# A change to a kernel

A Trainium2 kernel in raw Bass. Each change is traced through the code before it is run; then its result is given, and at the end why.

## The inputs

From the reference program:

~~~python
D_MODEL = 2048
BATCH = 1
SEQ = 256
DEPTH = 1
CTX_LEN = 256
GRID_W = 64
MIX_WIDTH = D_MODEL
HYENA_WIDTH = MIX_WIDTH // 2
HYENA_GROUPS = 8
HYENA_PROJ = 3 * HYENA_WIDTH
FILTER_BANDS = 16
FILTER_EMB = 1 + 2 * FILTER_BANDS
FILTER_HIDDEN = 64
FILTER_TARGET = 1e-2
FILTER_FAST_PCT = 0.3
FILTER_SLOW_PCT = 1.5
GLA_HEADS = 8
GLA_DV = (MIX_WIDTH - HYENA_WIDTH) // GLA_HEADS
GLA_DK = GLA_DV // 2
GLA_QK = GLA_HEADS * GLA_DK
GLA_V = GLA_HEADS * GLA_DV
GLA_RANK = 16
GLA_GATE_TAU = 16.0
GLA_CHUNK = 64
GLA_STATE_COLS = GLA_QK + GLA_V + 2 * GLA_RANK
GLA_PROJ = GLA_STATE_COLS + GLA_QK + GLA_V
IN_WIDTH = HYENA_PROJ + GLA_PROJ
D_FF = 5632
NORM_EPS = 1e-6
kernel_name = 'hybrid_hyena_gla_dit_block'
_drawn_inputs = setup_inputs
def setup_inputs(seed: int = 0) -> dict:
    key = jax.random.key(seed)
    ks = jax.random.split(key, 28)
    def nrm(k, shape, scale):
        return jax.random.normal(k, shape, jnp.float32) * scale
    d = D_MODEL
    return {
        'x': nrm(ks[0], (BATCH, SEQ, d), 1.0),
        'c': nrm(ks[1], (BATCH, d), 1.0),
        'ctx': nrm(ks[2], (BATCH, CTX_LEN, d), 1.0),
        'c_ctx': nrm(ks[3], (d,), 1.0),
        'w_mod': nrm(ks[4], (DEPTH, d, 6 * d), 0.5 * d ** -0.5),
        'b_mod': nrm(ks[5], (DEPTH, 6 * d), 0.02),
        'g_attn': 1.0 + nrm(ks[6], (DEPTH, d), 0.02),
        'w_in': nrm(ks[7], (DEPTH, d, IN_WIDTH), d ** -0.5),
        'hy_conv': nrm(ks[8], (DEPTH, 3, HYENA_PROJ), 3 ** -0.5),
        'hy_w1': nrm(ks[9], (DEPTH, FILTER_EMB, FILTER_HIDDEN), FILTER_EMB ** -0.5),
        'hy_b1': nrm(ks[10], (DEPTH, FILTER_HIDDEN), 0.1),
        'hy_freq': 1.0 + nrm(ks[11], (DEPTH, FILTER_HIDDEN), 0.02),
        'hy_w2': nrm(ks[12], (DEPTH, FILTER_HIDDEN, FILTER_HIDDEN), FILTER_HIDDEN ** -0.5),
        'hy_b2': nrm(ks[13], (DEPTH, FILTER_HIDDEN), 0.1),
        'hy_w3': nrm(ks[14], (DEPTH, FILTER_HIDDEN, 2 * HYENA_WIDTH), FILTER_HIDDEN ** -0.5),
        'hy_bias': nrm(ks[15], (DEPTH, HYENA_WIDTH), 0.5),
        'hy_out_g': 1.0 + nrm(ks[16], (DEPTH, HYENA_WIDTH), 0.02),
        'gla_wg_f': nrm(ks[17], (DEPTH, GLA_RANK, GLA_QK), GLA_RANK ** -0.5),
        'gla_bg_f': nrm(ks[18], (DEPTH, GLA_QK), 0.1),
        'gla_wg_b': nrm(ks[19], (DEPTH, GLA_RANK, GLA_QK), GLA_RANK ** -0.5),
        'gla_bg_b': nrm(ks[20], (DEPTH, GLA_QK), 0.1),
        'gla_out_g': 1.0 + nrm(ks[21], (DEPTH, GLA_DV), 0.02),
        'w_out': nrm(ks[22], (DEPTH, MIX_WIDTH, d), MIX_WIDTH ** -0.5),
        'g_ffn': 1.0 + nrm(ks[23], (DEPTH, d), 0.02),
        'ffn_w_up': nrm(ks[24], (DEPTH, d, 2 * D_FF), d ** -0.5),
        'ffn_conv': nrm(ks[25], (DEPTH, 3, 3, D_FF), 9 ** -0.5),
        'ffn_w_down': nrm(ks[26], (DEPTH, D_FF, d), D_FF ** -0.5),
        'g_final': 1.0 + nrm(ks[27], (d,), 0.02),
    }
def setup_inputs(seed=0):
    import zlib
    import numpy as np
    out = dict(_drawn_inputs(seed))
    spreads = {}
    factors = {'c_ctx': 3.357,
     'g_attn': 5.981,
     'hy_freq': 8.0,
     'hy_out_g': 8.0,
     'gla_wg_f': 3.255,
     'gla_bg_f': 8.0,
     'gla_wg_b': 2.834,
     'gla_bg_b': 8.0,
     'gla_out_g': 8.0,
     'g_ffn': 8.0,
     'g_final': 2.827}
    for name, (base, spread) in spreads.items():
        noise = np.random.default_rng([zlib.crc32(name.encode()), seed]).standard_normal(out[name].shape)
        drawn = base * np.exp(spread * noise) if base else spread * noise
        out[name] = jnp.asarray(drawn.astype(out[name].dtype))
    for name, factor in factors.items():
        out[name] = (out[name] * factor).astype(out[name].dtype)
    return out
~~~

## The kernel

This version passes the check below. Parts that the changes do not touch are left out, as marked.

~~~python
from contextlib import ExitStack
import numpy as np
import concourse.bass as bass
from concourse import mybir
ALU = mybir.AluOpType
ACT = mybir.ActivationFunctionType
AXX = mybir.AxisListType.X
F32 = mybir.dt.float32
F32R = mybir.dt.float32r
I32 = mybir.dt.int32
P = 128
D = 2048
T = 256
KT = D // P
HYW = 1024
HEADS, DK, DV, CH = 8, 64, 128, 64
RANK = 16
FF = 5632
FT = FF // P
EPS = 1e-6
GRID_W = 64
NB, BANDS, HID = 33, 16, 64
# ... lines 23 to 34 left out
G_R, G_Q, G_KV, G_G = 12, 13, 15, 18
NGRP = 22
RING = 6
QA, QB = 0, 16
def quad_of(G):
    if G < G_KV:
        return QB + G
    if G < G_G:
        return QB + G_KV + 2 * (G - G_KV)
    return QB + G_KV + 6 + (G - G_G)
QC = quad_of(NGRP - 1) + 1
QD = QC + 8
QE = QD + 2 * (FT // 2)
QEND = QE + 22
NUP = FT // 2
NGATE = KT
V_C, V_CC, V_GA, V_GF, V_HB, V_HG, V_GG, V_FR, V_B1, V_B2 = 0, 16, 32, 48, 64, 72, 80, 81, 82, 83
V_BM, V_HC, V_FC = 84, 180, 252
NV = V_FC + 9 * FT
# ... lines 54 to 77 left out
    def wait(self, back=0):
        self.eng.wait_ge(self.sem, self.base + self.n - back)
def build(nc, a, out):
    with ExitStack() as ctx:
# ... lines 82 to 87 left out
        hx_hi = at("hx_hi", 48, [P, KT, T], F32R)
# ... lines 89 to 93 left out
        vec = at("vec", 128, [P, NV])
# ... lines 95 to 99 left out
        ss = at("ss", 131.75, [P, 8])
        rs = at("rs", 131.875, [P, 4])
        ss3 = at("ss3", 132, [P, 8])
        eps = at("eps", 132.125, [P, 1])
        con = at("con", 132.25, [P, 10, P])
        mask = at("mask", 137.25, [P, 2, CH], I32)
        sel = at("sel", 137.75, [4, 2])
        xtok = at("xtok", 48, [P, 2, D])
        ctok = at("ctok", 64, [P, 2, D])
        cvec = at("cvec", 80, [P, KT, P], F32R)
        w3 = at("w3", 88, [HID, 2 * HYW])
        diag = at("diag", 88, [P, 4, P])
        decay = at("decay", 96, [P, 2, HYW])
        pack = at("pack", 104, [P, 7, P])
        fwd_a = at("fwd_a", 108, [P, 2, 512])
        taps = at("taps", 112, [P, 2, 2 * HYW])
        xn = at("xn", 138, [P, KT, T])
        cn = at("cn", 154, [P, KT, T])
        junk = at("junk", 138, [P, D])
        hsum = at("hsum", 170, [P, 2, HYW])
        hdif = at("hdif", 178, [P, 2, HYW])
# ... lines 121 to 126 left out
        sr = at("sr", 194, [HID, T])
        h1 = at("h1", 195, [HID, T])
        h2 = at("h2", 196, [HID, T])
        fwd = at("fwd", 138, [P, 2, 512])
# ... lines 131 to 142 left out
        kre = at("kre", 190, [P, 2, HYW])
        kim = at("kim", 198, [P, 2, HYW])
# ... lines 145 to 176 left out
        graw = at("graw", 16, [P, D])
# ... lines 178 to 180 left out
        gfb = at("gfb", 64, [P, D])
        gfin = at("gfin", 72, [P, D])
        dr = at("dr", 198, [P, 2, 2, 512])
        ft_ = at("ft_", 124, [P, 2, 512])
        ps = ctx.enter_context(nc.psum_tensor("ps", [P, 8, 512], F32))
        names = """conds ident_in packed consts_in cload xload ctxload fload wload3 tables raw0 raw1 raw2 raw3 raw4 raw5 hi_ready lo_dve lo_pool pe_done
            mod_in0 mod_in1 mod_used gate_in gate_scale gate_used act_own dve_own pool_own
            vt_ps cond_sb vt_sb sc_done cv_hi cv_zero cv_ready rows_ps rows_sb col_ps
            sq_done rstd_done diag_ready xn_ps xn_act xn_dve
            f1_ps f1_arg f1_sb f2_ps f2_arg f2_sb h3_ps h3_sb row0 sd_done kf_ps kf_sb
            gx_ready hx_f32 hx_pool hx_hi_ready hx_ready hc_hi_ready hc_ready grp_ps mid_tap hy_evac z_done zt_ps zt_sb dft_ps cplx y_ps y2_done
            y3_done hsq_done hms_ps hln gln hrt_done hy_f32 hy_hi hy_mix r_evac q_evac kv_act kv_dve g_evac red_ps red_sb
            wg_zero wg_in rT_ready rT_one la_ps la_exp la_done cum_ps exps pairs_in kdc u_ps sc_set states o_ps gsq_done gms_ps grt_done g_f32 g_prod g_hi g_mix scm_zero
            x_again ga_bias ga_ps ga_ready wo_ps wo_evac xm_done ssm rstd2 dg2 xt_ps h2_f32 h2_hi h2_ready
            ap_zero cw_now a_evac conv_done silu_done act_f32 act_h act_ready
            gfin_in gf_bias gf_ps gf_ready dn_ps dn_evac dn_sum ssf rstd3 rinv rsum dn_mul xg epsok fin0 fin1 out_done""".split()
        S = {n: ctx.enter_context(nc.semaphore(n)) for n in names}
        RAW = [S[f"raw{i}"] for i in range(RING)]
        MOD = [S["mod_in0"], S["mod_in1"]]
        w_mod, w_in, w_out = a["w_mod"][0], a["w_in"][0], a["w_out"][0]
        w_up, w_down, b_mod = a["ffn_w_up"][0], a["ffn_w_down"][0], a["b_mod"][0]
        def piece(w, k0, kn, c0, cn):
            cols = slice(c0, c0 + cn) if isinstance(c0, int) else bass.ds(c0, cn)
            return w[k0 * P:(k0 + kn) * P, cols].rearrange("(t p) c -> p t c", p=P)
        def ident(n=P):
# ... lines 206 to 213 stand in the diff
                n = 4 * q + l
                return slot_of(n), len(earlier(n)) + 1
# ... lines 216 to 224 left out
        def round_sub(act, q, l, n=1024):
            r, count = place(q, l)
            act.wait_ge(RAW[r], count * 16)
            act.activation(hi[:, r, 0:n], raw[:, r, 0:n], ACT.Copy).then_inc(S["hi_ready"], 1)
        def rest_sub(eng, q, l, n=1024):
            r, _ = place(q, l)
            eng.wait_ge(S["hi_ready"], (q + l // 4) * 4 + l % 4 + 1)
            eng.tensor_tensor(lo[:, r, 0:n], raw[:, r, 0:n], hi[:, r, 0:n].bitcast(F32), ALU.subtract)\
                .then_inc(S["lo_dve" if l % 4 < 3 else "lo_pool"], 1)
# ... lines 234 to 264 left out
        def _(sp):
            def row(v, n):
                return v.rearrange("(a n) -> a n", n=n)
            def a_sub(l):
                load_sub(sp, QA, l, piece(w_mod, 2 * (l % 8), 2, 512 * (l // 8), 512), 2, 512)
            tables = a["con"].rearrange("p (k n) -> p k n", k=10)
            sp.dma_start(con[:, K_ID, :], tables[:, K_ID, :]).then_inc(S["ident_in"], 16)
# ... lines 272 to 313 stand in the diff
                    load_sub(sp, quad_of(G), s, src, kn, cn)
                    for m in MODS[G, s]:
                        if m >= 2:
                            sp.wait_ge(S["mod_used"], m - 1)
# ... lines 318 to 329 left out
            for l in range(32):
                load_sub(sp, QC, l, piece(w_out, 2 * (l % 8), 2, 512 * (l // 8), 512), 2, 512)
                if l == 5:
# ... lines 333 to 346 stand in the diff
                g, s = divmod(l, 22)
                load_sub(sp, QE, l, piece(w_down, 2 * s, 2, 512 * g, 512), 2, 512)
                if l == 1:
                    sp.wait_ge(S["pe_done"], 4 * QE)
                    sp.dma_start(gfb[:, :], b_mod[5 * D:6 * D].partition_broadcast(P)).then_inc(S["gf_bias"], 16)
# ... lines 352 to 357 left out
        def _(pe):
# ... lines 359 to 380 left out
            def tok_sub(q, l, s, last, tiles):
# ... lines 382 to 393 left out
                mm.then_inc(S["pe_done"], 1)
# ... lines 395 to 440 stand in the diff
                    src = (xtok, ctok)[j // 2]
                    mm = pe.matmul(ps[:, 4 + t % 4, P * j:P * j + P], src[:, j % 2, P * t:P * t + P], diag[:, j, :],
                                   start=True, stop=True)
                mm.then_inc(S["xn_ps"], 1)
# ... lines 445 to 451 stand in the diff
                mm.then_inc(S["col_ps"], 1)
            for g in range(8):
                for s in range(8):
# ... lines 455 to 469 left out
                                       stop=(s == 7 and k == 1))
# ... lines 471 to 504 stand in the diff
                if h == 0:
                    pe.wait_ge(S["xn_act"], KT)
                    pe.wait_ge(S["xn_dve"], KT)
                else:
                    pe.wait_ge(S["y2_done"], 4 * h)
# ... lines 510 to 798 left out
        def _(act):
            def f(o, i, fn, sem, **kw):
                act.activation(o, i, fn, **kw).then_inc(S[sem], 1)
            act.wait_ge(S["cond_sb"], 1)
            f(sc[:, :, :], vec[:, 0:32].rearrange("p (a b) -> p a b", a=2), ACT.Silu, "sc_done")
            act.wait_ge(S["sc_done"], 1)
            act.wait_ge(S["cv_zero"], 1)
            for j in range(2):
                f(cvec[:, :, 2 * j], sc[:, j, :], ACT.Copy, "cv_hi")
            def turn_evac(t):
# ... lines 809 to 851 stand in the diff
                half, col, jg = HY[G]
                dst = {C_V: bv, C_X1: bx1, C_X0: bx0}[col]
                if half == 0:
                    act.wait_ge(S["hx_ready"], KT // 2)
# ... lines 856 to 865 left out
                for jj in range(2):
                    tile = col // P + 4 * half + 2 * jg + jj
                    f(dst[:, 2 * jg + jj, :], ps[:, 2 * (G % 2) + jj, 0:T], ACT.Copy, "mid_tap",
                      scale=vec[:, V_HC + 24 + tile:V_HC + 25 + tile])
# ... lines 870 to 906 left out
            def gla(slot):
# ... lines 908 to 930 left out
                if slot - 1 in PROD:
                    p = PROD[slot - 1]
                    act.wait_ge(S["g_prod"], p + 1)
# ... lines 934 to 948 stand in the diff
                        hy_mid(G - 1)
# ... lines 950 to 968 left out
            for g in range(4):
                for s in range(8):
                    round_sub(act, QC + 2 * g, s)
                    if g == 0:
# ... lines 973 to 978 stand in the diff
            for j in range(8):
                act.wait_ge(S["h2_f32"], 2 * j + 2)
                f(hx_hi[:, 2 * j:2 * j + 2, :], h2f[:, j % 2, :, :], ACT.Copy, "h2_hi")
            def silu_of(i):
                act.wait_ge(S["conv_done"], i + 1)
                f(cv[:, :, :], cv[:, :, :], ACT.Silu, "silu_done")
            def act_hi_of(i):
                act.wait_ge(S["act_f32"], i + 1)
# ... lines 987 to 993 stand in the diff
                            act.wait_ge(S["conv_done"], i)
# ... lines 995 to 1033 left out
        def _(dve):
            own = Own(dve, S["dve_own"])
            def sg_(ins, sem):
                ins.then_inc(S[sem], 1)
# ... lines 1038 to 1045 left out
                    sg_(dve.tensor_scalar(dst, src, sc[:, 0, k:k + 1], None, ALU.mult), "mod_used")
                else:
                    dve.wait_ge(S["mod_used"], m)
                    sg_(dve.scalar_tensor_tensor(dst, src, sc[:, 0, k:k + 1], dst, ALU.mult, ALU.add), "mod_used")
            sg_(dve.memset(eps[:, :], EPS), "epsok")
            dve.wait_ge(S["vt_ps"], 1)
            sg_(dve.tensor_copy(vec[:, 0:32], ps[:, 3, 0:32]), "cond_sb")
# ... lines 1053 to 1056 left out
            def sine_arg(src, b, sem):
                own(dve.tensor_scalar(sa[:, :], src, vec[0:HID, b:b + 1], vec[0:HID, V_FR:V_FR + 1], ALU.add, ALU.mult))
                own.wait()
                own(dve.tensor_scalar(sk[:, :], sa[:, :], 1.0 / (2 * np.pi), 12582912.0, ALU.mult, ALU.add))
                own.wait()
                own(dve.tensor_scalar(sk[:, :], sk[:, :], 12582912.0, None, ALU.subtract))
                own.wait()
                own(dve.scalar_tensor_tensor(sr[:, :], sk[:, :], -6.28125, sa[:, :], ALU.mult, ALU.add))
                own.wait()
                own(dve.scalar_tensor_tensor(sr[:, :], sk[:, :], 6.28125 - 2 * np.pi, sr[:, :], ALU.mult, ALU.add))
                own.wait()
                sg_(dve.tensor_scalar(sr[:, :], sr[:, :], 3.1415925, -3.1415925, ALU.min, ALU.max), sem)
            def turn_evac(t):
                dve.wait_ge(S["xn_ps"], t + 1)
                sg_(dve.tensor_copy(xn[:, t, :], ps[:, 4 + t % 4, 0:T]), "xn_dve")
                sg_(dve.tensor_copy(cn[:, t, :], ps[:, 4 + t % 4, T:2 * T]), "xn_dve")
            def rows_out(g):
                dve.wait_ge(S["pe_done"], 8 * (g + 1))
# ... lines 1075 to 1117 stand in the diff
            for j in range(2):
                sg_(dve.scalar_tensor_tensor(gx[:, j, :], mcol[:, j, 16:32], 1.0, vec[:, V_GA:V_GA + 16], ALU.add, ALU.mult),
                    "gx_ready")
            dve.wait_ge(S["gx_ready"], 4)
# ... lines 1122 to 1142 left out
                    sg_(dve.tensor_tensor(m2[:, 0:8], ps[:, 2, 256:264], vec[:, V_BM + 48:V_BM + 56], ALU.add), "red_sb")
# ... lines 1144 to 1176 left out
                        sg_(dve.tensor_tensor(yf[:, 3, :], yf[:, 3, :], t0, ALU.add), "cplx")
# ... lines 1178 to 1257 left out
            for G in range(NGRP):
                for s in range(subs_of(G)):
# ... lines 1260 to 1266 stand in the diff
                    if 1 <= G <= G_R and s == 2:
                        hy_sides(G - 1)
# ... lines 1269 to 1278 left out
                        sg_(dve.tensor_scalar(qt[:, 2 * j:2 * j + 2, :], ps[:, b:b + 2, 0:T], DK ** -0.5, None, ALU.mult), "q_evac")
# ... lines 1280 to 1309 left out
            for g in range(4):
                for s in range(8):
# ... lines 1312 to 1315 left out
                    if (g, s) == (0, 7):
                        dve.wait_ge(S["ga_ps"], 1)
                        dve.wait_ge(S["ga_bias"], 16)
# ... lines 1319 to 1324 stand in the diff
            dve.wait_ge(S["rstd2"], 1)
            own(dve.reciprocal(rs[:, 0:2], rs[:, 0:2]))
            own.wait()
            for t in range(2):
                sg_(dve.tensor_scalar(dg[:, t, :], ident(), rs[:, t:t + 1], None, ALU.mult), "dg2")
# ... lines 1330 to 1350 left out
                sg_(dve.tensor_tensor(a32[:, :, :], ps[:, 2:4, 0:T], cv[:, :, :], ALU.mult), "act_f32")
# ... lines 1352 to 1378 left out
            def gate_piece(i):
                dve.wait_ge(S["gate_used"], i)
                sg_(dve.tensor_copy(gsc[:, :], sc[:, 0, bass.ds(i - 1, 1)]), "gate_scale")
                dve.wait_ge(S["gate_scale"], i)
                dve.wait_ge(S["gate_in"], i * 16)
# ... lines 1384 to 1390 stand in the diff
                        gate_of(i - 1)
                    if s == 4 and not first:
# ... lines 1393 to 1409 left out
                    eng.tensor_tensor(xm[:, t, cs], xm[:, t, cs], gfin[:, cs], ALU.mult).then_inc(S["xg"], 1)
            def dn_out(g):
                if g < 2:
                    dve.wait_ge(S["dn_evac"], 2 * g + 2)
                    src = lambda t: dr[:, g, t, :]
                else:
                    dve.wait_ge(S["pe_done"], 4 * QE + 22 * (g + 1))
                    src = lambda t: ps[:, 2 * (g % 2) + t, :]
# ... lines 1418 to 1424 left out
                    sg_(dve.tensor_tensor(gfb[:, :], ps[:, 4:8, :].rearrange("p a b -> p (a b)"), gfb[:, :], ALU.add), "gf_ready")
# ... lines 1426 to 1430 left out
            sg_(dve.tensor_reduce(rs[:, 2:4], ss3[:, :].rearrange("p (t g) -> p t g", t=2), AXX, ALU.add), "rsum")
# ... lines 1432 to 1435 left out
            sg_(dve.tensor_scalar(xm[:, 1, :], xm[:, 1, :], rs[:, 3:4], None, ALU.mult), "fin1")
        @block.gpsimd
        def _(pool):
            def sg_(ins, sem):
# ... lines 1440 to 1455 stand in the diff
                    pool.wait_ge(S["hy_evac"], 20 if h else 8)
                    sg_(pool.tensor_tensor(bv[:, :, :], bv[:, :, :], bx1[:, :, :], ALU.mult), "z_done")
                if step == 1:
                    pool.wait_ge(S["y2_done"], 4 * (h + 1))
                    pool.wait_ge(S["hy_evac"], 24 if h else 12)
                    sg_(pool.tensor_tensor(bv[:, :, :], bv[:, :, :], bx0[:, :, :], ALU.mult), "y3_done")
# ... lines 1462 to 1465 left out
            def gla(slot):
# ... lines 1467 to 1473 left out
                if slot - 1 in PROD:
                    p = PROD[slot - 1]
                    pool.wait_ge(S["g_hi"], p + 1)
                    sg_(pool.tensor_tensor(gm_lo[:, 2 * p:2 * p + 2, :], sg[:, 2 * p:2 * p + 2, :],
# ... lines 1478 to 1489 stand in the diff
                    if (G, s) == (G_R, 3):
                        pool.wait_ge(S["cplx"], 2)
# ... lines 1492 to 1497 left out
            for g in range(4):
                for s in range(8):
                    if s % 4 == 3:
# ... lines 1501 to 1511 stand in the diff
                rest_sub(pool, QE, l)
                if l in (51, 59, 79):
# ... lines 1514 to 1518 left out
                        sg_(pool.tensor_tensor(xm[:, t, cs], xm[:, t, cs], gfin[:, cs], ALU.mult), "xg")
def constants():
# ... lines 1521 to 1524 left out
    con = np.zeros((P, 10, P), np.float32)
# ... lines 1526 to 1553 left out
        "con": con.reshape(P, -1), "mask": np.tile(m, (1, 2)), "sel": np.array([[1, 0], [1, 0], [0, 1], [0, 1]], np.float32),
        "fwd": tiles(fw), "inv": tiles(iv), "decay": tiles(dec), "zfeat": np.ascontiguousarray(z.T, np.float32),
# ... lines 1556 to 1572 left out
~~~

## The check

Each version is built for the chip and then run in the instruction-level simulator with its race detector on. The run must end, and the outputs must be finite and agree with the reference within bounds. A version can fail by a data race, a semaphore race, a deadlock, NaN or inf, wrong values, a read of memory that it has not written, or a refusal by the build. The simulator fills memory that was never written with NaN and refuses most reads of bytes that still belong to an earlier tile.

## Change 1, to the kernel above

~~~diff
--- before.py
+++ after.py
@@ -206,8 +206,7 @@
             return con[0:n, K_ID, 0:n]
         def u_slot(d, c):
             return (5, {(0, 0): 0, (0, 2): 1, (1, 2): 2}[d, c]) if c % 2 == 0 else (6, {(0, 1): 0, (1, 1): 1, (1, 3): 2}[d, c])
-        TURNS = [(4, 5), (4, 7), (5, 1), (5, 3), (5, 5), (5, 7), (6, 1), (6, 3)]
-        EVACS = [(4, 7), (5, 1), (5, 3), (5, 5), (5, 7), (6, 1), (6, 3), (6, 5)]
+        L_OUT, L_SPEC, L_NYQ, L_TURN, LAG = 10, 23, 39, 41, 3
         block = ctx.enter_context(nc.Block())
         def place(q, l):
             if isinstance(q, int):
@@ -272,42 +271,44 @@
             sp.wait_ge(S["row0"], 1)
             for r0, v in ((V_C, a["c"][0]), (V_CC, a["c_ctx"])):
                 sp.dma_start(pack[r0:r0 + 16, 0, :], row(v, P)).then_inc(S["conds"], 16)
-            for l in range(3):
-                a_sub(l)
+            a_sub(0)
+            a_sub(1)
             for r0, v in ((V_GA, a["g_attn"][0]), (V_GF, a["g_ffn"][0]), (V_HB, a["hy_bias"][0]),
                           (V_HG, a["hy_out_g"][0]), (V_GG, a["gla_out_g"][0])):
                 n = v.shape[0] // P
                 sp.dma_start(pack[r0:r0 + n, 0, :], row(v, P)).then_inc(S["packed"], 16)
-            a_sub(3)
+            a_sub(2)
             for r0, v in ((V_FR, a["hy_freq"]), (V_B1, a["hy_b1"]), (V_B2, a["hy_b2"])):
                 sp.dma_start(pack[r0:r0 + 1, 0, 0:HID], v).then_inc(S["packed"], 16)
-            sp.dma_start(pack[0:96, 1, :], row(b_mod, P)).then_inc(S["packed"], 16)
-            a_sub(4)
-            sp.dma_start(pack[0:72, 2, :], a["hy_conv"][0].rearrange("k (a n) -> (k a) n", n=P)).then_inc(S["packed"], 16)
-            fc = a["ffn_conv"][0].rearrange("y x (a n) -> (y x a) n", n=P)
-            for i in range(4):
-                sp.dma_start(pack[0:99, 3 + i, :], fc[99 * i:99 * i + 99, :]).then_inc(S["packed"], 16)
-            a_sub(5)
+            a_sub(3)
             sp.dma_start(zf[:, :], a["zfeat"]).then_inc(S["fload"], 16)
             sp.dma_start(w1[:, :], a["hy_w1"][0]).then_inc(S["fload"], 16)
             sp.dma_start(w2[:, :], a["hy_w2"][0]).then_inc(S["fload"], 16)
-            sp.dma_start(mask[:, :, :], a["mask"].rearrange("p (t c) -> p t c", t=2)).then_inc(S["cload"], 16)
             sp.dma_start(sel[:, :], a["sel"]).then_inc(S["cload"], 16)
-            sp.dma_start(con[:, 1:10, :], tables[:, 1:10, :]).then_inc(S["consts_in"], 16)
-            a_sub(6)
-            sp.dma_start(w3[:, :], a["hy_w3"][0]).then_inc(S["wload3"], 16)
-            sp.dma_start(decay[:, :, :], a["decay"].rearrange("p (t c) -> p t c", t=2)).then_inc(S["wload3"], 16)
-            for l in range(7, 10):
+            fc = a["ffn_conv"][0].rearrange("y x (a n) -> (y x a) n", n=P)
+            for l in range(4, 64):
                 a_sub(l)
-            sp.dma_start(xtok[:, :, :], a["x"][0].rearrange("(t p) c -> p t c", p=P)).then_inc(S["xload"], 16)
-            for l in range(10, 13):
-                a_sub(l)
-            sp.dma_start(ctok[:, :, :], a["ctx"][0].rearrange("(t p) c -> p t c", p=P)).then_inc(S["ctxload"], 16)
-            for l in range(13, 16):
-                a_sub(l)
-            sp.dma_start(fwd_a[:, :, :], a["fwd"].rearrange("p (t c) -> p t c", t=2)).then_inc(S["wload3"], 16)
-            for l in range(16, 64):
-                a_sub(l)
+                if l == 6:
+                    sp.dma_start(w3[:, :], a["hy_w3"][0]).then_inc(S["wload3"], 16)
+                if l == 9:
+                    sp.dma_start(decay[:, :, :], a["decay"].rearrange("p (t c) -> p t c", t=2)).then_inc(S["wload3"], 16)
+                if l == 13:
+                    sp.dma_start(pack[0:96, 1, :], row(b_mod, P)).then_inc(S["packed"], 16)
+                    sp.dma_start(pack[0:72, 2, :], a["hy_conv"][0].rearrange("k (a n) -> (k a) n", n=P)).then_inc(S["packed"], 16)
+                if 14 <= l < 18:
+                    i = l - 14
+                    sp.dma_start(pack[0:99, 3 + i, :], fc[99 * i:99 * i + 99, :]).then_inc(S["packed"], 16)
+                if l == 19:
+                    sp.dma_start(fwd_a[:, :, :], a["fwd"].rearrange("p (t c) -> p t c", t=2)).then_inc(S["wload3"], 16)
+                if l in (23, 26):
+                    t = (l - 23) // 3
+                    sp.dma_start(xtok[:, t, :], a["x"][0][P * t:P * t + P]).then_inc(S["xload"], 16)
+                if l in (29, 32):
+                    t = (l - 29) // 3
+                    sp.dma_start(ctok[:, t, :], a["ctx"][0][P * t:P * t + P]).then_inc(S["ctxload"], 16)
+                if l == 36:
+                    sp.dma_start(con[:, 1:10, :], tables[:, 1:10, :]).then_inc(S["consts_in"], 16)
+                    sp.dma_start(mask[:, :, :], a["mask"].rearrange("p (t c) -> p t c", t=2)).then_inc(S["cload"], 16)
             for G in range(NGRP):
                 for s in range(subs_of(G)):
                     src, kn, cn = sub_src(G, s)
@@ -333,14 +334,15 @@
                     sp.wait_ge(S["o_ps"], 4)
                     sp.dma_start(xm[:, :, :], a["x"][0].rearrange("(t p) c -> p t c", p=P)).then_inc(S["x_again"], 16)
                     sp.dma_start(gab[:, :], b_mod[2 * D:3 * D].partition_broadcast(P)).then_inc(S["ga_bias"], 16)
-            def up_loads(i):
+            def up_loads(i, gate=False):
                 for s in range(8):
+                    if s == 3 and gate:
+                        sp.wait_ge(S["gate_used"], i)
+                        sp.dma_start(graw[:, :], w_mod[bass.ds(i * P - P, P), 5 * D:6 * D]).then_inc(S["gate_in"], 16)
                     load_sub(sp, QD + i * 2, s, piece(w_up, 4 * (s % 4), 4, i * 256 + FF * (s // 4), 256), 4, 256)
             up_loads(0)
             with sp.Fori(1, NGATE + 1) as i:
-                sp.wait_ge(S["gate_used"], i)
-                sp.dma_start(graw[:, :], w_mod[bass.ds(i * P - P, P), 5 * D:6 * D]).then_inc(S["gate_in"], 16)
-                up_loads(i)
+                up_loads(i, gate=True)
             with sp.Fori(NGATE + 1, NUP) as i:
                 up_loads(i)
             for l in range(88):
@@ -395,46 +397,51 @@
             pe.wait_ge(S["ident_in"], 16)
             pe.wait_ge(S["conds"], 32)
             pe.transpose(ps[:, 3, 0:32], pack[0:32, 0, :], ident(32)).then_inc(S["vt_ps"], 1)
-            def turn_vectors():
-                pe.wait_ge(S["packed"], 14 * 16)
-                pe.wait_ge(S["cond_sb"], 1)
-                for i, (n, c0) in enumerate(((84, V_C), (96, V_BM), (72, V_HC))):
+            def turn_vectors(part):
+                if part == 0:
+                    pe.wait_ge(S["cond_sb"], 1)
+                else:
+                    pe.wait_ge(S["vt_sb"], part)
+                pe.wait_ge(S["packed"], (8, 12, 14)[part] * 16)
+                for i, n, c0 in (((0, 84, V_C),), ((1, 96, V_BM), (2, 72, V_HC), (3, 99, V_FC), (4, 99, V_FC + 99)),
+                                 ((5, 99, 0), (6, 99, 99)))[part]:
                     pe.transpose(ps[:, 3, c0:c0 + n], pack[0:n, i, :], ident(n)).then_inc(S["vt_ps"], 1)
-                for i in range(4):
-                    pe.transpose(ps[:, 4, 99 * i:99 * i + 99], pack[0:99, 3 + i, :], ident(99)).then_inc(S["vt_ps"], 1)
             def filter_hidden(w, x, sem, bank):
                 pe.matmul(ps[0:HID, bank, 0:T], w, x, start=True, stop=True).then_inc(sem, 1)
-            def filter_out(j0):
-                for j in range(j0, j0 + 4):
-                    if j >= 4:
-                        pe.wait_ge(S["h3_sb"], j - 3)
-                    t, c = divmod(j, 4)
-                    pe.matmul(ps[:, 4 + j % 4, :], h2[:, P * t:P * t + P], w3[:, 512 * c:512 * c + 512],
-                              start=True, stop=True).then_inc(S["h3_ps"], 1)
-            def spectrum(part):
-                src = (hsum, hdif)[part]
-                pe.wait_ge(S["wload3"], 48)
-                for j in range(4):
-                    n = 4 * part + j
-                    f, c = divmod(j, 2)
+            def filter_out(j):
+                if j == 0:
+                    pe.wait_ge(S["f2_sb"], 1)
+                    pe.wait_ge(S["wload3"], 16)
+                if j >= 4:
+                    pe.wait_ge(S["h3_sb"], j - 3)
+                t, c = divmod(j, 4)
+                pe.matmul(ps[:, 4 + j % 4, :], h2[:, P * t:P * t + P], w3[:, 512 * c:512 * c + 512],
+                          start=True, stop=True).then_inc(S["h3_ps"], 1)
+            def spectrum(n, t):
+                part, j = divmod(n, 4)
+                f, c = divmod(j, 2)
+                if t == 0:
+                    if n == 0:
+                        pe.wait_ge(S["wload3"], 48)
+                        pe.wait_ge(S["h3_sb"], 8)
                     if n >= 4:
                         pe.wait_ge(S["kf_sb"], n - 3)
-                    else:
-                        pe.wait_ge(S["h3_sb"], 8)
-                    for t in range(2):
-                        mm = pe.matmul(ps[:, 4 + j, :], fwd_a[:, t, 256 * part + P * f:256 * part + P * f + P],
-                                       src[:, t, 512 * c:512 * c + 512], start=(t == 0), stop=(t == 1))
+                    pe.wait_ge(S["sd_done"], part + 1)
+                mm = pe.matmul(ps[:, 4 + j, :], fwd_a[:, t, 256 * part + P * f:256 * part + P * f + P],
+                               (hsum, hdif)[part][:, t, 512 * c:512 * c + 512], start=(t == 0), stop=(t == 1))
+                if t == 1:
                     mm.then_inc(S["kf_ps"], 1)
-            def nyquist():
-                for c in range(2):
-                    pe.wait_ge(S["kf_sb"], 5 + c)
-                    for t in range(2):
-                        mm = pe.matmul(ps[0:1, 4 + c, :], fwd_a[:, t, 256:257], hsum[:, t, 512 * c:512 * c + 512],
-                                       start=(t == 0), stop=(t == 1))
-                    mm.then_inc(S["kf_ps"], 1)
+            def nyquist(c):
+                pe.wait_ge(S["kf_sb"], 5 + c)
+                for t in range(2):
+                    mm = pe.matmul(ps[0:1, 4 + c, :], fwd_a[:, t, 256:257], hsum[:, t, 512 * c:512 * c + 512],
+                                   start=(t == 0), stop=(t == 1))
+                mm.then_inc(S["kf_ps"], 1)
             def norm_turn(t):
+                if t == 0:
+                    pe.wait_ge(S["diag_ready"], 4)
                 if t < 4:
-                    pe.wait_ge(S["kf_sb"], 10)
+                    pe.wait_ge(S["kf_sb"], 10 if t < 2 else 5 + t)
                 else:
                     pe.wait_ge(S[("xn_act", "xn_dve")[t % 2]], 2 * ((t - 4) // 2 + 1))
                 for j in range(4):
@@ -445,7 +452,7 @@
             def rows_to_cols(g):
                 pe.wait_ge(S["rows_sb"], g + 1)
                 if g == 0:
-                    pe.wait_ge(S["cload"], 32)
+                    pe.wait_ge(S["cload"], 16)
                 for c in range(4):
                     mm = pe.matmul(ps[:, 2, 2 * (4 * g + c):2 * (4 * g + c) + 2], rows4[:, g % 2, P * c:P * c + P],
                                    sel[:, :], start=True, stop=True)
@@ -471,34 +478,22 @@
                     mm.then_inc(S["pe_done"], 1)
                     if g >= 1 and s == 5:
                         rows_to_cols(g - 1)
-                    if (g, s) == (0, 2):
-                        turn_vectors()
-                    if (g, s) == (0, 5):
+                    if l in (2, 21, 25):
+                        turn_vectors((2, 21, 25).index(l))
+                    if l == 4:
                         pe.wait_ge(S["fload"], 48)
-                        pe.wait_ge(S["vt_sb"], 2)
                         filter_hidden(w1[:, :], zf[:, :], S["f1_ps"], 5)
-                    if (g, s) == (1, 1):
+                    if l == 7:
                         pe.wait_ge(S["f1_sb"], 1)
                         filter_hidden(w2[:, :], h1[:, :], S["f2_ps"], 6)
-                    if (g, s) == (1, 5):
-                        pe.wait_ge(S["f2_sb"], 1)
-                        pe.wait_ge(S["wload3"], 32)
-                        filter_out(0)
-                    if (g, s) == (2, 1):
-                        filter_out(4)
-                    if (g, s) == (3, 4):
-                        pe.wait_ge(S["sd_done"], 1)
-                        spectrum(0)
-                    if (g, s) == (4, 0):
-                        pe.wait_ge(S["sd_done"], 2)
-                        spectrum(1)
-                    if (g, s) == (4, 3):
-                        nyquist()
-                    if (g, s) in TURNS:
-                        if (g, s) == TURNS[0]:
-                            pe.wait_ge(S["diag_ready"], 4)
-                        for t in range(2):
-                            norm_turn(2 * TURNS.index((g, s)) + t)
+                    if L_OUT <= l < L_OUT + 8:
+                        filter_out(l - L_OUT)
+                    if L_SPEC <= l < L_SPEC + 16:
+                        spectrum(*divmod(l - L_SPEC, 2))
+                    if L_NYQ <= l < L_NYQ + 2:
+                        nyquist(l - L_NYQ)
+                    if L_TURN <= l < L_TURN + KT:
+                        norm_turn(l - L_TURN)
             rows_to_cols(7)
             def turn_z(h):
                 pe.wait_ge(S["z_done"], h + 1)
@@ -809,43 +804,39 @@
                 act.wait_ge(S["xn_ps"], t + 1)
                 f(xn[:, t, :], ps[:, 4 + t % 4, 0:T], ACT.Copy, "xn_act")
                 f(cn[:, t, :], ps[:, 4 + t % 4, T:2 * T], ACT.Copy, "xn_act")
-            SQUARES = [(1, 6), (2, 0), (2, 3), (2, 5)]
             def square_in(j):
-                act.wait_ge(S["xload" if j < 2 else "ctxload"], 16)
+                act.wait_ge(S["xload" if j < 2 else "ctxload"], 16 * (j % 2 + 1))
                 if j:
                     act.wait_ge(S["sq_done"], j)
                 act.activation(junk[:, :], (xtok, ctok)[j // 2][:, j % 2, :], ACT.Square, accum_out=ss[:, j:j + 1])\
                     .then_inc(S["sq_done"], 1)
-            for g in range(8):
-                for s in range(8):
-                    round_sub(act, QA, 8 * g + s)
-                    if (g, s) == (1, 0):
-                        act.wait_ge(S["f1_arg"], 1)
-                        f(h1[:, :], sr[:, :], ACT.Sin, "f1_sb")
-                    if (g, s) == (1, 4):
-                        act.wait_ge(S["f2_arg"], 1)
-                        f(h2[:, :], sr[:, :], ACT.Sin, "f2_sb")
-                    if (g, s) in SQUARES:
-                        square_in(SQUARES.index((g, s)))
-                    if (g, s) == (2, 6):
-                        act.wait_ge(S["sq_done"], 4)
-                        act.wait_ge(S["epsok"], 1)
-                        f(rs[:, 0:4], ss[:, 0:4], ACT.Sqrt, "rstd_done", scale=1.0 / D, bias=eps[:, 0:1])
-                    for part, at_ in ((0, (3, 6)), (1, (4, 2))):
-                        if (g, s) == at_:
-                            for j in range(4):
-                                act.wait_ge(S["kf_ps"], 4 * part + j + 1)
-                                if part == 0 and j == 0:
-                                    act.wait_ge(S["h3_ps"], 8)
-                                f((kre, kim)[part][:, j // 2, 512 * (j % 2):512 * (j % 2) + 512], ps[:, 4 + j, :],
-                                  ACT.Copy, "kf_sb")
-                    if (g, s) == (4, 5):
-                        for c in range(2):
-                            act.wait_ge(S["kf_ps"], 9 + c)
-                            act.wait_ge(S["kf_sb"], 8)
-                            f(kim[0:1, 0, 512 * c:512 * c + 512], ps[0:1, 4 + c, :], ACT.Copy, "kf_sb")
-                    if (g, s) in EVACS:
-                        turn_evac(2 * EVACS.index((g, s)))
+            for l in range(64):
+                round_sub(act, QA, l)
+                if l == 6:
+                    act.wait_ge(S["f1_arg"], 1)
+                    f(h1[:, :], sr[:, :], ACT.Sin, "f1_sb")
+                if l == 9:
+                    act.wait_ge(S["f2_arg"], 1)
+                    f(h2[:, :], sr[:, :], ACT.Sin, "f2_sb")
+                if l in (28, 31, 34, 37):
+                    square_in((l - 28) // 3)
+                if l == 38:
+                    act.wait_ge(S["sq_done"], 4)
+                    act.wait_ge(S["epsok"], 1)
+                    f(rs[:, 0:4], ss[:, 0:4], ACT.Sqrt, "rstd_done", scale=1.0 / D, bias=eps[:, 0:1])
+                n, odd = divmod(l - LAG - L_SPEC, 2)
+                if odd and 0 <= n < 8:
+                    part, j = divmod(n, 4)
+                    act.wait_ge(S["kf_ps"], n + 1)
+                    f((kre, kim)[part][:, j // 2, 512 * (j % 2):512 * (j % 2) + 512], ps[:, 4 + j, :], ACT.Copy, "kf_sb")
+                c = l - LAG - L_NYQ
+                if 0 <= c < 2:
+                    act.wait_ge(S["kf_ps"], 9 + c)
+                    act.wait_ge(S["kf_sb"], 8)
+                    f(kim[0:1, 0, 512 * c:512 * c + 512], ps[0:1, 4 + c, :], ACT.Copy, "kf_sb")
+                t = l - LAG - L_TURN
+                if 0 <= t < KT and t % 2 == 0:
+                    turn_evac(t)
             def operand_hi(t, src, dst, j, sem):
                 f(dst[:, t, :], src[:, t, :], ACT.Identity, sem, scale=gx[:, j, t:t + 1], bias=mcol[:, j, t:t + 1])
             def hy_mid(G):
@@ -934,15 +925,18 @@
                     f(gm_hi[:, 2 * p:2 * p + 2, :], sg[:, 2 * p:2 * p + 2, :], ACT.Copy, "g_hi")
             HYS = {(5, 2): (0, 0), (7, 3): (0, 1), (8, 1): (0, 2), (8, 3): (0, 3),
                    (11, 2): (1, 0), (G_Q + 1, 0): (1, 1), (G_Q + 1, 1): (1, 2), (G_Q + 1, 3): (1, 3)}
+            for s in range(4):
+                round_sub(act, QB, s)
+            act.wait_ge(S["vt_sb"], 3)
             act.wait_ge(S["gx_ready"], 4)
             act.wait_ge(S["xn_dve"], KT)
             act.wait_ge(S["xn_act"], KT)
+            for t in range(KT):
+                operand_hi(t, xn, hx_hi, 0, "hx_hi_ready")
             for G in range(NGRP):
                 for s in range(subs_of(G)):
-                    if G == 0:
-                        for t in range(4 * s, 4 * s + 4):
-                            operand_hi(t, xn, hx_hi, 0, "hx_hi_ready")
-                    round_sub(act, quad_of(G), s, 128 if G == G_R else 1024)
+                    if G > 0:
+                        round_sub(act, quad_of(G), s, 128 if G == G_R else 1024)
                     if 1 <= G < 5:
                         operand_hi(4 * G - 4 + s, cn, hc_hi, 1, "hc_hi_ready")
                     if 1 <= G <= G_R and s == 2:
@@ -973,6 +967,8 @@
                         gla(16 + s)
                     if g >= 1 and s == 3:
                         ssq(g - 1)
+            for s in range(4):
+                round_sub(act, QD, s)
             ssq(3)
             act.wait_ge(S["rsum"], 1)
             f(rs[:, 0:2], rs[:, 0:2], ACT.Sqrt, "rstd2", scale=1.0 / D, bias=eps[:, 0:1])
@@ -987,7 +983,7 @@
                 f(act_hi[:, bass.ds(i * 2, 2), :], a32[:, :, :], ACT.Copy, "act_h")
             def up_body(i, first):
                 q = QD + i * 2
-                for s in range(8):
+                for s in range(4 if first else 0, 8):
                     if s == 7:
                         act.wait_ge(S["pe_done"], q * 4 + 4)
                         if not first:
@@ -1075,43 +1071,57 @@
                 if g >= 2:
                     dve.wait_ge(S["col_ps"], g - 1)
                 sg_(dve.tensor_copy(rows4[:, g % 2, :], ps[0:4, g % 2, :]), "rows_sb")
-            for g in range(8):
-                for s in range(8):
-                    l = 8 * g + s
-                    if l % 4 != 3:
-                        rest_sub(dve, QA, l)
-                    if (g, s) == (0, 4):
-                        dve.wait_ge(S["vt_ps"], 8)
-                        sg_(dve.tensor_copy(vec[:, 32:252], ps[:, 3, 32:252]), "vt_sb")
-                        sg_(dve.tensor_copy(vec[:, 252:NV], ps[:, 4, 0:NV - 252]), "vt_sb")
-                    if (g, s) == (0, 6):
-                        dve.wait_ge(S["vt_sb"], 2)
-                        dve.wait_ge(S["f1_ps"], 1)
-                        sine_arg(ps[0:HID, 5, 0:T], V_B1, "f1_arg")
-                    if (g, s) == (1, 3):
-                        dve.wait_ge(S["f2_ps"], 1)
-                        dve.wait_ge(S["f1_sb"], 1)
-                        sine_arg(ps[0:HID, 6, 0:T], V_B2, "f2_arg")
-                    if g >= 1 and s == 2:
-                        rows_out(g - 1)
-                    for j0, at_ in ((0, (1, 7)), (4, (2, 3))):
-                        if (g, s) == at_:
-                            dve.wait_ge(S["wload3"], 32)
-                            for j in range(j0, j0 + 4):
-                                t, c = divmod(j, 4)
-                                dve.wait_ge(S["h3_ps"], j + 1)
-                                sg_(dve.tensor_tensor(taps[:, t, 512 * c:512 * c + 512], ps[:, 4 + j % 4, :],
-                                                      decay[:, t, 512 * (c % 2):512 * (c % 2) + 512], ALU.mult), "h3_sb")
-                    if (g, s) == (2, 6):
-                        dve.wait_ge(S["rstd_done"], 1)
-                        own(dve.reciprocal(rs[:, 0:4], rs[:, 0:4]))
-                        own.wait()
-                        for j in range(4):
-                            sg_(dve.tensor_scalar(diag[:, j, :], ident(), rs[:, j:j + 1], None, ALU.mult), "diag_ready")
-                    if (g, s) in EVACS:
-                        turn_evac(2 * EVACS.index((g, s)) + 1)
+            def tap(j):
+                t, c = divmod(j, 4)
+                if j == 0:
+                    dve.wait_ge(S["wload3"], 32)
+                dve.wait_ge(S["h3_ps"], j + 1)
+                sg_(dve.tensor_tensor(taps[:, t, 512 * c:512 * c + 512], ps[:, 4 + j % 4, :],
+                                      decay[:, t, 512 * (c % 2):512 * (c % 2) + 512], ALU.mult), "h3_sb")
+            for l in range(64):
+                if l % 4 != 3:
+                    rest_sub(dve, QA, l)
+                if l == 3:
+                    dve.wait_ge(S["vt_ps"], 2)
+                    sg_(dve.tensor_copy(vec[:, 32:84], ps[:, 3, 32:84]), "vt_sb")
+                if l == 5:
+                    dve.wait_ge(S["vt_sb"], 1)
+                    dve.wait_ge(S["f1_ps"], 1)
+                    sine_arg(ps[0:HID, 5, 0:T], V_B1, "f1_arg")
+                if l == 8:
+                    dve.wait_ge(S["f2_ps"], 1)
+                    dve.wait_ge(S["f1_sb"], 1)
+                    sine_arg(ps[0:HID, 6, 0:T], V_B2, "f2_arg")
+                if 0 <= l - L_OUT - LAG < 8:
+                    tap(l - L_OUT - LAG)
+                if l == L_OUT + LAG + 8:
+                    dve.wait_ge(S["h3_sb"], 8)
+                    dve.wait_ge(S["row0"], 2)
+                    sg_(dve.tensor_tensor(hsum[:, :, :], taps[:, :, 0:HYW], taps[:, :, HYW:2 * HYW], ALU.add), "sd_done")
+                if l == L_OUT + LAG + 10:
+                    sg_(dve.tensor_tensor(hdif[:, :, :], taps[:, :, 0:HYW], taps[:, :, HYW:2 * HYW], ALU.subtract), "sd_done")
+                if l == 24:
+                    dve.wait_ge(S["vt_ps"], 6)
+                    sg_(dve.tensor_copy(vec[:, 84:450], ps[:, 3, 84:450]), "vt_sb")
+                if l == 28:
+                    dve.wait_ge(S["vt_ps"], 8)
+                    sg_(dve.tensor_copy(vec[:, 450:NV], ps[:, 3, 0:NV - 450]), "vt_sb")
+                if l % 8 == 2 and l > 8:
+                    rows_out(l // 8 - 1)
+                if l == 40:
+                    dve.wait_ge(S["rstd_done"], 1)
+                    own(dve.reciprocal(rs[:, 0:4], rs[:, 0:4]))
+                    own.wait()
+                    for j in range(4):
+                        sg_(dve.tensor_scalar(diag[:, j, :], ident(), rs[:, j:j + 1], None, ALU.mult), "diag_ready")
+                t = l - LAG - L_TURN
+                if 0 <= t < KT and t % 2:
+                    turn_evac(t)
+            for s in range(3):
+                rest_sub(dve, QB, s)
             rows_out(7)
             dve.wait_ge(S["col_ps"], 8)
+            dve.wait_ge(S["vt_sb"], 3)
             for j in range(2):
                 sg_(dve.tensor_tensor(mcol[:, j, :], ps[:, 2, j:64:2], vec[:, V_BM:V_BM + 32], ALU.add), "gx_ready")
             dve.wait_ge(S["gx_ready"], 2)
@@ -1260,7 +1270,7 @@
                     if G == 0:
                         for t in range(4 * s, 4 * s + 4):
                             operand_lo(t, xn, hx_lo, hx_hi, 0, "hx_hi_ready", "hx_ready")
-                    if s % 4 != 3:
+                    if s % 4 != 3 and G > 0:
                         rest_sub(dve, quad_of(G), s, 128 if G == G_R else 1024)
                     if 1 <= G < 5:
                         operand_lo(4 * G - 4 + s, cn, hc_lo, hc_hi, 1, "hc_hi_ready", "hc_ready")
@@ -1319,6 +1329,8 @@
                         sg_(dve.tensor_tensor(gab[:, :], ps[:, 4:8, :].rearrange("p a b -> p (a b)"), gab[:, :], ALU.add), "ga_ready")
                     if g >= 1 and s == 2:
                         wo_out(g - 1)
+            for s in range(3):
+                rest_sub(dve, QD, s)
             wo_out(3)
             dve.wait_ge(S["ssm"], 8)
             sg_(dve.tensor_reduce(rs[:, 0:2], ss[:, :].rearrange("p (t g) -> p t g", t=2), AXX, ALU.add), "rsum")
@@ -1384,7 +1396,7 @@
                 sg_(dve.scalar_tensor_tensor(gacc[:, :], graw[:, :], gsc[:, 0:1], gacc[:, :], ALU.mult, ALU.add), "gate_used")
             def up_body(i, first, piece):
                 q = QD + i * 2
-                for s in range(8):
+                for s in range(4 if first else 0, 8):
                     if s % 4 != 3:
                         rest_sub(dve, q, s)
                     if s == 2 and not first:
@@ -1440,16 +1452,12 @@
                 ins.then_inc(S[sem], 1)
             sg_(pool.memset(pack[:, 0, :], 0.0), "row0")
             sg_(pool.memset(cvec[:, :, :].bitcast(F32), 0.0), "cv_zero")
-            for g in range(8):
-                for s in (3, 7):
-                    rest_sub(pool, QA, 8 * g + s)
-                    if (g, s) == (2, 7):
-                        pool.wait_ge(S["h3_sb"], 8)
-                        sg_(pool.memset(taps[0:1, 0, HYW:2 * HYW], 0.0), "row0")
-                        pool.wait_ge(S["row0"], 2)
-                        sg_(pool.tensor_tensor(hsum[:, :, :], taps[:, :, 0:HYW], taps[:, :, HYW:2 * HYW], ALU.add), "sd_done")
-                    if (g, s) == (3, 3):
-                        sg_(pool.tensor_tensor(hdif[:, :, :], taps[:, :, 0:HYW], taps[:, :, HYW:2 * HYW], ALU.subtract), "sd_done")
+            for l in range(3, 64, 4):
+                rest_sub(pool, QA, l)
+                if l == 19:
+                    pool.wait_ge(S["h3_sb"], 4)
+                    sg_(pool.memset(taps[0:1, 0, HYW:2 * HYW], 0.0), "row0")
+                    pool.wait_ge(S["row0"], 2)
             PSTEP = {(4, 3): (0, 0), (7, 3): (0, 1), (8, 3): (0, 2), (10, 3): (1, 0), (G_Q, 3): (1, 1), (G_Q + 1, 3): (1, 2)}
             def hyena(h, step):
                 if step == 0:
@@ -1478,12 +1486,14 @@
                                            gm_hi[:, 2 * p:2 * p + 2, :].bitcast(F32), ALU.subtract), "g_mix")
             for G in range(NGRP):
                 for s in range(subs_of(G)):
+                    if (G, s) == (0, 0):
+                        rest_sub(pool, QB, 3)
                     if G == 0:
                         for t in range(4 * s + 1, 4 * s + 4, 2):
                             pool.wait_ge(S["hx_f32"], t // 2 + 1)
                             pool.wait_ge(S["hx_hi_ready"], t + 1)
                             sg_(pool.tensor_tensor(hx_lo[:, t, :], hf[:, 1, :], hx_hi[:, t, :].bitcast(F32), ALU.subtract), "hx_pool")
-                    if s % 4 == 3:
+                    if s % 4 == 3 and G > 0:
                         rest_sub(pool, quad_of(G), s, 128 if G == G_R else 1024)
                     if (G, s) in PSTEP:
                         hyena(*PSTEP[G, s])
@@ -1501,11 +1511,13 @@
                         rest_sub(pool, QC + 2 * g, s)
                     if g == 0:
                         gla(16 + s)
+            rest_sub(pool, QD, 3)
             pool.wait_ge(S["ssm"], 8)
             sg_(pool.memset(ap[:, :, :, :], 0.0), "ap_zero")
             pool.wait_ge(S["pe_done"], 4 * QD)
             sg_(pool.memset(gacc[:, :], 0.0), "gate_used")
-            with pool.Fori(0, NUP) as i:
+            rest_sub(pool, QD, 7)
+            with pool.Fori(1, NUP) as i:
                 rest_sub(pool, QD + i * 2, 3)
                 rest_sub(pool, QD + i * 2, 7)
             for l in range(3, 88, 4):
~~~

### Trace

1. Hunks in order.
- `TURNS`/`EVACS` become `L_OUT, L_SPEC, L_NYQ, L_TURN, LAG = 10, 23, 39, 41, 3`.
- SP: side loads are spread over l=0..36. xtok and ctok are split in halves on `xload`/`ctxload`, and sel and mask are far apart on `cload`.
- SP `up_loads`: the graw load moves after s=2.
- PE: vector transposes in three parts, all in bank 3. Filter, spectrum, nyquist and turns go one per sub (banks 4..7). The `cload` wait drops to 16.
- ACT: same work re-timed, the `h3_ps` wait removed, and QB subs 0..3 and QD subs 0..3 rounded early.
- DVE: taps, `hsum`, `hdif`, `vt_sb` in three pieces, and QB/QD rests early.
- Pool: loses hsum/hdif, QB sub 3 and QD subs 3 and 7 are peeled, loop from 1.

2. Bank 3 and `vt_ps`. The conds transpose makes 1 and part 0 makes 2. Part 1 has four transposes at columns 84, 180, 252, 351, ending at 450 and making 6. Part 2 has two and makes 8. DVE waits are 2, 6, 8. NV=252+396=648, so the last copy is `ps[:, 3, 0:198]`, exactly 99+99. Can part 2 overwrite columns 84..198 before they are copied? PE waits `vt_sb` 2, the completion of the l=24 copy. Part 1 waits `vt_sb` 1, and part 0 waits `cond_sb`. No overlap in bank 3.

3. Vec readers. `sine_arg` reads columns 81..83 after `vt_sb` 1, inside 32:84. DVE's mcol and ACT's later scales both wait `vt_sb` 3. The `V_GA` columns come from part 0. Pack row 0 needs 8 DMAs, 5+3=8, and `packed` 128 matches. b_mod is issued after load 13. Assuming the unseen `load_sub` waits for the old slot user's matmul, that is far past PE's l=2 wait.

4. Front chain: PE l=2, DVE l=3, PE l=4 (`f1_ps`), DVE l=5, ACT l=6, PE l=7, DVE l=8, ACT l=9, PE l=10. Each waits on an earlier sub. With six slots load 9 needs about `pe_done` 4, so the chain closes without a cycle.

5. Taps. PE `filter_out(j)` runs at l=10+j, DVE `tap(j)` at l=13+j. PE j=4 (l=14) waits `h3_sb` 1, from DVE l=13; j=7 (l=17) waits 4, from l=16. Banks 5 and 6 were read by `sine_arg` before `f1_sb`/`f2_sb`, which PE has awaited. Pool at l=19 waits `h3_sb` 4, which covers t=0, c=2,3, exactly the row it zeroes. Later taps write t=1. DVE `hsum` at l=21 waits `h3_sb` 8 and `row0` 2. `hdif` follows on the same engine and reads taps already awaited.

6. Spectrum. l=23..38 gives n=0..7; ACT evacuates n at l=27+2n, last 41. PE n=4 (l=31) waits `kf_sb` 1, n=7 (l=37) waits 4 from ACT l=33. Nyquist at l=39,40 waits 5 and 6 and is evacuated at 42,43 after `kf_sb` 8, so `kim` row 0 is overwritten in order. Is the removed `h3_ps` wait needed? kre at 190..198 covers sr, h1, h2. `kf_ps` 1 comes from PE after all h2 reads, PE had awaited `h3_sb` 8, and the Trainium skill's tensor engine page says matmuls complete in program order. Ordered.

7. Turns. PE l=41 waits `diag_ready` 4 (DVE l=40, from ACT l=38) and `kf_sb` 10 (ACT l=43). Load 43 needs about `pe_done` 38, while 42 is posted before PE stalls. t=4 at l=45 waits `xn_act` 2 from ACT l=44; t=5 at 46 waits `xn_dve` 2 from DVE l=45. The last evacuations are at 58 and 59. diag at 88..90 overlays w3, last read at l=17 and awaited through `h3_ps` 8. xtok reads by PE follow the squares through `sq_done` 4, `rstd_done`, `diag_ready`.

8. Partial counts. `square_in(0)` waits `xload` 16 while the second half (issued at l=26) may be in flight. PE l=10 waits `wload3` 16 with decay out. PE l=21 waits `packed` 192 with the last two `fc` loads possibly out. The Trainium skill's DMA page warns that two in-flight DMAs sharing a semaphore can fill each other's count, so on silicon this may be a real hazard. Would the check flag it? Before the change PE waited `wload3` 32 at l=13, with fwd_a issuable after load 15, about `pe_done` 10, so the detector accepted this shape on one SP queue. That is evidence rather than proof; the risk stays open.

9. `cload` 32→16. sel is issued first; mask follows load 36, after PE's l=13 wait, so that wait is unambiguous. Do mask readers have their own wait for 32? Their lines are left out, as are those for `consts_in`. If they leaned only on PE's old wait, this may be a race. Unresolved.

10. Early QB. Loads 64..67 need matmuls up to about 61. PE then needs `rows_out(6)` at DVE l=58, not `rows_out(7)`. ACT rounds four subs, then waits `gx_ready`. Pool takes QB 3 at (0,0). Counts are unchanged and nothing is rounded twice. If `MODS[0, s]` with s<3 held m>=2, SP could wait on `mod_used` before load 67; that table is left out. hx_hi at 48..64 overlays xtok and is written only after both xn counts reach KT.

11. Early QD. ACT and DVE take s=0..3 and 0..2, Pool takes 3; the first bodies start at 4, and the skipped `s == 2` branch was `not first`. Pool's `rest_sub(pool, QD, 7)` follows its gacc memset, and the loop from 1 makes 21 trips, 22 with the peeled one. Loads depend on PE finishing w_out, which does not need `wo_out(3)`.

12. graw. At i=1, s=3, SP waits `gate_used` 1, Pool's memset after `pe_done` 4*QD; all eight iteration 0 loads are already issued. Later trips wait i, from the previous gate piece. DVE's `gate_in` wait only needs loads s=0..2, which depend on earlier matmuls. No cycle appears.

13. Weighing: every printed chain closes. What remains is the shared-semaphore DMA waits (C), an unseen mask wait (B) and unseen MODS placement (D). The riskiest new access is DVE's `hsum` over taps, closed by `dve.wait_ge(S["row0"], 2)` and the `h3_sb` 8 wait. The forecast is a pass.

Verdict before the run: it passes the check (chance of passing: 71 in 100).

### Result

The version failed with a semaphore race.

~~~text
SemaphoreRace: PE (I-1306) waits for semaphore $102 packed >= 192, which can be met by SP (I-193) (incremented it to 160), SP (I-196) (incremented it to 176), SP (I-199) (incremented it to 192) and also by SP (I-199) (incremented it to 192), SP (I-202) (incremented it to 208), SP (I-205) (incremented it to 224): on hardware the wait may pass after either.
~~~

## Trying a fix

Step 8 found it: PE's part 1 wait, `packed` 192, counts `fc` 0 and 1 (I-196, I-199), but I-202 and I-205 can supply increments. It must count all 14 loads: 224. Step 8's early `wload3` and `xload` waits, and `ctxload`, likewise become 32.

~~~diff
--- before.py
+++ after.py
@@ -403,5 +403,5 @@
                 else:
                     pe.wait_ge(S["vt_sb"], part)
-                pe.wait_ge(S["packed"], (8, 12, 14)[part] * 16)
+                pe.wait_ge(S["packed"], (8, 14, 14)[part] * 16)
                 for i, n, c0 in (((0, 84, V_C),), ((1, 96, V_BM), (2, 72, V_HC), (3, 99, V_FC), (4, 99, V_FC + 99)),
                                  ((5, 99, 0), (6, 99, 99)))[part]:
@@ -412,5 +412,5 @@
                 if j == 0:
                     pe.wait_ge(S["f2_sb"], 1)
-                    pe.wait_ge(S["wload3"], 16)
+                    pe.wait_ge(S["wload3"], 32)
                 if j >= 4:
                     pe.wait_ge(S["h3_sb"], j - 3)
@@ -806,5 +806,5 @@
                 f(cn[:, t, :], ps[:, 4 + t % 4, T:2 * T], ACT.Copy, "xn_act")
             def square_in(j):
-                act.wait_ge(S["xload" if j < 2 else "ctxload"], 16 * (j % 2 + 1))
+                act.wait_ge(S["xload" if j < 2 else "ctxload"], 32)
                 if j:
                     act.wait_ge(S["sq_done"], j)
~~~

`packed` 224, `xload` 32 and `ctxload` 32 are totals, so no uncounted increment remains. `fwd_a`, issued after load 19, likely follows PE's `wload3` 32 wait through `pe_done`. All counted loads are issued before the sub that waits, so no new cycle appears: `fc` by l=17 for PE's l=21, `decay` by l=9 for l=10. Left-out mask and `MODS` lines could still hide a second fault, so a pass is likely, not certain. Chance of passing: 75 in 100.

The patched version passed the check.

The message names the partial `packed` count as the fault, and the pass agrees with it. The waits on `wload3`, `xload` and `ctxload` were not tested alone, and the patched version was not run on a chip. The cure adds order: part 1 now awaits two `fc` copies that it does not transpose, `filter_out(0)` awaits `decay`, and `square_in(0)` and `square_in(2)` await halves that they do not read. "It must count all 14 loads" is too strong: separate semaphores for the groups would also do. "No uncounted increment remains" does not hold for part 0, whose wait for `packed` 128 stays below the total. That wait is safe if, as step 3 assumes of the left-out `load_sub`, load 13 is issued only after a matmul that follows PE's `l=2` wait.

## Why change 1 failed

An increment that a wait does not count is safe when it is ordered after that wait or after the increments counted. The last two `fc` copies had neither order. The Trainium skill's DMA page gives the ground: up to 16 engines finish independently, and DMAs in flight on one semaphore fill each other's count. By that wait alone, a chip could transpose `pack` rows that have not landed. Before the change, one wait covered `14 * 16`.

The trace in hindsight. Step 8 reached the right wait and the right rule, then let the earlier kernel's `wload3` 32 wait, with `fwd_a` issuable after load 15, weigh for a pass. That was no precedent. Load 15 likely reuses the slot of load 9, which was issued after `w3` and `decay` (`load_sub` and `slot_of` are left out). If these copies spread over the same engines, load 9's full count, awaited before that slot is freed, would put `fwd_a` after the counted increments, since an engine's increment lands only after that engine's earlier writes. Here the last `fc` copy follows load 17, which likely reuses the slot of load 11, issued before `b_mod` and `hy_conv`, so that slot wait gives no such order, and it does not follow PE's wait at `l=21` either.

Setting 14 increments against a threshold of 12, and looking for an order between the last two and either PE's wait or the counted copies, would have settled it. Step 13 repeated the doubt, yet named DVE's `hsum` as the riskiest new access and forecast a pass.

Step 3 checked part 0's count, 8, and not part 1's. The waits listed in step 8, `xload` 16 and `wload3` 16, have the same partial form (not run alone). Step 8 did not list `square_in(2)`'s wait for `ctxload` 16, which has the same form: the second half of ctok is issued after load 32, ahead of ACT's l=34. The patched version waits for 32 at each of these.

To carry over. Where a wait on a DMA semaphore stops below the total, as when one full wait or one load is split, check that it cannot also be met by the increments of a later DMA on that semaphore; an order of that DMA after the wait or after the increments it counts rules this out, sharing the SP queue alone does not.
